# A change to a kernel

A Trainium2 kernel in Tile. Each change is traced through the code before it is run; then its result is given, and at the end why.

## The inputs

From the reference program:

~~~python
D_MODEL = 1024
BATCH = 1
SEQ = 512
DEPTH = 2
GRID_W = 64
CTX_LEN = 256
MIX_W = D_MODEL
FN_W = MIX_W // 4
FN_GROUPS = 4
FN_GD = FN_W // FN_GROUPS
NA_HD = 64
NA_W = 3 * MIX_W // 8
NA_HEADS = NA_W // NA_HD
NA_KH = 8
NA_KW = 16
GLA_HEADS = 4
GLA_V_W = MIX_W - FN_W - NA_W
GLA_DV = GLA_V_W // GLA_HEADS
GLA_QK_W = GLA_V_W // 2
GLA_DK = GLA_QK_W // GLA_HEADS
GLA_RANK = 16
GLA_GATE_NORM = 16.0
GLA_CHUNK = 64
ROPE_BASE = 10000.0
D_FF = ((8 * D_MODEL // 3 + 255) // 256) * 256
N_IN = FN_W + 3 * NA_W + 2 * GLA_QK_W + 2 * GLA_V_W + 2 * GLA_RANK
EPS = 1e-6
kernel_name = "hybrid_fnet_natten_gla_prefix_block"
F32 = jnp.float32
_drawn_inputs = setup_inputs
def setup_inputs(seed: int = 0) -> dict:
    key = jax.random.key(seed)
    ks = jax.random.split(key, 20)
    nrm = lambda k, shape, s: jax.random.normal(k, shape, F32) * s
    return {
        "x": nrm(ks[0], (BATCH, SEQ, D_MODEL), 1.0),
        "c": nrm(ks[1], (BATCH, D_MODEL), 1.0),
        "ctx": nrm(ks[2], (BATCH, CTX_LEN, D_MODEL), 1.0),
        "c_ctx": nrm(ks[3], (D_MODEL,), 1.0),
        "ada_w": nrm(ks[4], (DEPTH, D_MODEL, 6 * D_MODEL), 0.5 * D_MODEL ** -0.5),
        "ada_b": nrm(ks[5], (DEPTH, 6 * D_MODEL), 0.01),
        "norm_mix": 1.0 + nrm(ks[6], (DEPTH, D_MODEL), 0.02),
        "norm_ffn": 1.0 + nrm(ks[7], (DEPTH, D_MODEL), 0.02),
        "w_in": nrm(ks[8], (DEPTH, D_MODEL, N_IN), D_MODEL ** -0.5),
        "fnet_w": nrm(ks[9], (DEPTH, FN_W, FN_W), FN_W ** -0.5),
        "na_q_norm": 1.0 + nrm(ks[10], (DEPTH, NA_HD), 0.02),
        "na_k_norm": 1.0 + nrm(ks[11], (DEPTH, NA_HD), 0.02),
        "na_rpb": nrm(ks[12], (DEPTH, NA_HEADS, 2 * NA_KH - 1, 2 * NA_KW - 1), 0.1),
        "gla_alpha_w": nrm(ks[13], (DEPTH, 2, GLA_RANK, GLA_QK_W), GLA_RANK ** -0.5),
        "gla_alpha_b": nrm(ks[14], (DEPTH, 2, GLA_QK_W), 0.1),
        "gla_o_norm": 1.0 + nrm(ks[15], (DEPTH, GLA_DV), 0.02),
        "w_out": nrm(ks[16], (DEPTH, MIX_W, D_MODEL), MIX_W ** -0.5),
        "ffn_w1": nrm(ks[17], (DEPTH, D_MODEL, D_FF), D_MODEL ** -0.5),
        "ffn_w3": nrm(ks[18], (DEPTH, D_MODEL, D_FF), D_MODEL ** -0.5),
        "ffn_w2": nrm(ks[19], (DEPTH, D_FF, D_MODEL), D_FF ** -0.5),
    }
def setup_inputs(seed=0):
    import zlib
    import numpy as np
    out = dict(_drawn_inputs(seed))
    spreads = {}
    factors = {'ada_b': 3.68,
     'norm_mix': 7.434,
     'norm_ffn': 6.552,
     'na_q_norm': 8.0,
     'na_k_norm': 8.0,
     'na_rpb': 8.0,
     'gla_alpha_b': 7.155,
     'gla_o_norm': 8.0}
    for name, (base, spread) in spreads.items():
        noise = np.random.default_rng([zlib.crc32(name.encode()), seed]).standard_normal(out[name].shape)
        drawn = base * np.exp(spread * noise) if base else spread * noise
        out[name] = __import__('jax').numpy.asarray(drawn.astype(out[name].dtype))
    for name, factor in factors.items():
        out[name] = (out[name] * factor).astype(out[name].dtype)
    return out
~~~

## The kernel

This version passes the check below. Parts that the changes do not touch are left out, as marked.

~~~python
from contextlib import ExitStack
import numpy as np
import concourse.bacc as bacc
import concourse.bass as bass
import concourse.tile as tile
from concourse import mybir
from concourse.bass_utils import run_bass_kernel_spmd
F32 = mybir.dt.float32
F32R = mybir.dt.float32r
U32 = mybir.dt.uint32
AF = mybir.ActivationFunctionType
ALU = mybir.AluOpType
AX = mybir.AxisListType.X
PSUM = bass.MemoryType.PSUM
DM = 1024
KD = 8
TL, TC = 512, 256
DEPTH = 2
NFF = 22
EPS = 1e-6
NEG = -1e30
FF_PARTS = ((0, 8), (8, 15), (15, 22))
def _consts():
    f = np.float32
    c = {}
    c["ident"] = np.eye(128, dtype=f)
    s = np.arange(128)[:, None]
    t = np.arange(128)[None, :]
    same = (s // 64) == (t // 64)
# ... lines 30 to 50 left out
    def dft(L):
        i = np.arange(L)
        th = 2 * np.pi * ((i[:, None] * i[None, :]) % L) / L
        return np.stack([np.cos(th), np.sin(th)]) / np.sqrt(L)
# ... lines 55 to 77 left out
def _layout(inp):
# ... lines 79 to 108 left out
    h["ogain"] = np.tile(a["gla_o_norm"], (1, 4)).reshape(DEPTH, 1, 384)
    w = a["w_out"].reshape(DEPTH, KD, 128, KD, 128)
    h["woa"] = w[:, [5, 6, 7, 0, 1]].transpose(0, 3, 2, 1, 4)
    h["wob"] = w[:, 2:5].transpose(0, 3, 2, 1, 4)
    w = np.stack([a["ffn_w1"], a["ffn_w3"]], 1).reshape(DEPTH, 2, KD, 128, NFF, 128)
    h["w13"] = w.transpose(0, 4, 3, 1, 2, 5)
# ... lines 115 to 118 left out
def hybrid_kernel(tc, d, out, dbg=None):
    nc = tc.nc
    ctx = ExitStack()
    V, S, G, T = nc.vector, nc.scalar, nc.gpsimd, nc.tensor
    def pool(stack, name, side=None, bufs=1, space=None):
        kw = {"space": space} if space is not None else {}
        if side:
            kw["side"] = side
        return stack.enter_context(tc.tile_pool(name=name, bufs=bufs, reuse_waits="tile", **kw))
    uid = [0]
    def mk(p, shape, dt=F32, tag=None, bufs=None):
        uid[0] += 1
        kw = {}
        if bufs:
            kw["bufs"] = bufs
        return p.tile(shape, dt, tag=tag or f"u{uid[0]}", name=f"{tag or 'u'}_{uid[0]}", **kw)
    def dump(name, ap):
        if dbg and name in dbg:
            nc.sync.dma_start(out=dbg[name], in_=ap)
    psp = pool(ctx, "psum", space=PSUM)
    PA = lambda: mk(psp, [128, 512], F32, "a", 3)
    PB = lambda: mk(psp, [128, 512], F32, "b", 2)
    PY = lambda: mk(psp, [128, 512], F32, "y", 1)
    PM = lambda: mk(psp, [128, 512], F32, "m", 2)
    turn = [0]
    def dense(kinds):
        turn[0] += 1
        return {"a": PA, "b": PB, "m": PM, "y": PY}[kinds[turn[0] % len(kinds)]]()
    last_mm = [None]
    def mm(o, l, r, start, stop):
        last_mm[0] = T.matmul(o, lhsT=l, rhs=r, start=start, stop=stop, skip_group_check=True).ins
    def mm3(o, lh, ll, rh, rl, start, stop):
        mm(o, lh, rh, start, False)
        mm(o, ll, rh, False, False)
        mm(o, lh, rl, False, stop)
    def tt(e, o, a, b, op):
        e.tensor_tensor(out=o, in0=a, in1=b, op=op)
    def stt(o, a, s, b, op0, op1):
        V.scalar_tensor_tensor(out=o, in0=a, scalar=s, in1=b, op0=op0, op1=op1)
    def act(o, i, f=AF.Identity, **kw):
        S.activation(out=o, in_=i, func=f, **kw)
    def split(src, h, l, e=V):
        act(h, src, AF.Copy)
        tt(e, l, src, h.bitcast(F32), ALU.subtract)
    cp = pool(ctx, "const", "left")
    def const(name, shape, dt=F32, p=cp):
        t = mk(p, shape, dt)
        nc.sync.dma_start(out=t, in_=d[name])
        return t
# ... lines 168 to 171 left out
    def open_x(name, ctx_too=True):
        st_ = ExitStack()
        xp = pool(st_, f"x{name}", "left")
        x = [(mk(xp, [128, TL]), mk(xp, [128, TC]) if ctx_too else None) for _ in range(KD)][::-1]
        return st_, [a for a, _ in x], [b for _, b in x if ctx_too]
    def load_x(xs, src):
        for k in range(KD):
            nc.sync.dma_start(out=xs[k], in_=src[:, k])
# ... lines 180 to 187 left out
    cth = mk(cp, [128, KD, 2])
    act(cth, cin, AF.Tanh, scale=0.5)
    cu = mk(cp, [128, KD, 2])
    stt(cu, cth, 1.0, cin, ALU.add, ALU.mult)
    V.tensor_scalar(out=c32[:, :, 0:2], in0=cu, scalar1=0.5, scalar2=None, op0=ALU.mult)
    ident = const("ident", [128, 128])
    clock = [0]
    due = {}
    def later(lag, fn):
        due.setdefault(clock[0] + lag, []).append(fn)
    def tick():
        clock[0] += 1
        for fn in due.pop(clock[0], []):
            fn()
    def flush():
        while due:
            tick()
    modT = [mk(cp, [128, 2, 48]) for _ in range(DEPTH)]
    smod = [mk(cp, [128, 2, 2, KD]) for _ in range(DEPTH)]
    def ada_steps(l, qs, rawp, bufs, PS, nk=4, pool_streams=(1,)):
        chunks = [(q, j, h) for q in qs for j in range(4) for h in range(0, KD, nk)]
        wide = 4 if l else 2
        def load(q, j, h):
            w = mk(rawp, [128, nk, 512], F32, "adaw", bufs)
            nc.sync.dma_start(out=w, in_=d["adaw"][3 * l + q - 1, j, :, h:h + nk])
            return w
        nxt = load(*chunks[0])
        for n, (q, j, h) in enumerate(chunks):
            yield
            w, nxt = nxt, None
            both = l + 1 < DEPTH or q == 0
            per = 2 if both else 4
            if h == 0:
                accs = [mk(rawp, [128, 512], F32, "adac", wide) for s in range(2 if both else 1)]
            for i in range(nk):
                k = h + i
                for s, acc in enumerate(accs):
                    cv, start = c32[:, k, s:s + 1], k == 0
                    if s in pool_streams:
                        x = acc if start else w[:, i]
                        act(x, w[:, i], AF.Identity, scale=cv)
                        if not start:
                            tt(G, acc, acc, x, ALU.add)
                    elif start:
                        V.tensor_scalar(out=acc, in0=w[:, i], scalar1=cv, scalar2=None, op0=ALU.mult)
                    else:
                        stt(acc, w[:, i], cv, acc, ALU.mult, ALU.add)
            if h == 0 and j % per == 0:
                sums = []
            if h + nk == KD:
                sums += accs
                while sums and (len(sums) == wide or j % per == per - 1):
                    g0 = 32 * (len(accs) * (j % per + 1) - len(sums))
                    if g0 == 0:
                        sb = mk(rawp, [128, 512], F32, "adas", 1)
                    ps = PS()
                    for i, acc in enumerate(sums):
                        mm(ps[g0 + 32 * i:g0 + 32 * i + 32, :], pick, acc, True, True)
                    act(sb[g0:g0 + 32 * len(sums), :], ps[g0:g0 + 32 * len(sums), :], AF.Copy)
                    sums = []
            if n + 1 < len(chunks):
                nxt = load(*chunks[n + 1])
            if h + nk == KD and j % 2 and (both or j == 3):
                ada_finish(l, q, sb, PS, *((j - 1, 2) if both else (0, 1)))
    def ada_finish(l, q, sb, PS, j0, ns):
        tp, nj = PS(), 4 // ns
        for i in range(4):
            T.transpose(tp[:, 128 * i:128 * i + 128], sb[:, 128 * i:128 * i + 128], ident)
        v = tp.rearrange("p (i j s x) -> p x s i j", i=4, j=nj, s=ns)[:, 0]
        part = slice(16 * q + 4 * j0, 16 * q + 4 * (j0 + nj))
        for s in range(ns):
            tt(V, modT[l][:, s, part].rearrange("p (j i) -> p i j", i=4), v[:, s],
               adab[l][:, part].rearrange("p (j i) -> p i j", i=4), ALU.add)
            if j0 + nj < 4:
                continue
            if q == 0:
                stt(smod[l][:, s, 0], modT[l][:, s, 8:16], 1.0, nmix[l], ALU.add, ALU.mult)
            if q == 2:
                stt(smod[l][:, s, 1], modT[l][:, s, 32:40], 1.0, nffn[l], ALU.add, ALU.mult)
    adab, nmix, nffn = [[mk(cp, [128, n]) for _ in range(DEPTH)] for n in (48, KD, KD)]
    def load_ada_consts(l):
        for lst, nm in ((adab, "adab"), (nmix, "nmix"), (nffn, "nffn")):
            nc.sync.dma_start(out=lst[l], in_=d[nm][l])
    drp = pool(ctx, "scratch", space=bass.MemoryType.DRAM)
    def ada_first(n, rawp, bufs):
        w = mk(rawp, [128, KD, 2, 128], F32, "adaw", bufs)
        nc.sync.dma_start(out=w, in_=d["ada0"][n])
        def products():
            ps = PA()
            for k in range(KD):
                for a in range(2):
                    g = 64 * a + 32 * (k % 2)
                    mm(ps[g:g + 32, 0:128], c32[:, k, :], w[:, k, a], k < 2, k >= KD - 2)
            sb = mk(rawp, [128, 128], F32, "adas", 2)
            act(sb, ps[:, 0:128], AF.Copy)
            return sb
        def finish(sb):
            tp = PA()
            T.transpose(tp[:, 0:128], sb, ident)
            v = tp[:, 0:128].rearrange("p (a r s) -> p s a r", a=2, r=2)
            red = mk(rawp, [128, 2, 2], F32, "adar", 2)
            V.tensor_reduce(out=red, in_=v[:, 0:2], op=ALU.add, axis=AX)
            tt(V, modT[0][:, :, n:16:8], red, adab[0][:, None, n:16:8].to_broadcast([128, 2, 2]), ALU.add)
            stt(smod[0][:, :, 0, n:n + 1], modT[0][:, :, 8 + n:9 + n], 1.0,
                nmix[0][:, None, n:n + 1].to_broadcast([128, 2, 1]), ALU.add, ALU.mult)
        return products, finish
    def norm_add(acc, x, k, tp, e, ps=None):
        part = acc if ps is None else ps
        if k == 0:
            act(part, x, AF.Square)
            return
        sq = mk(tp, [128, TL], F32, "nsq", 2)[:, :x.shape[-1]]
        act(sq, x, AF.Square)
        tt(e, acc if k == KD - 1 else part, part, sq, ALU.add)
    def norm_acc(xs, n, tp, e):
        acc = mk(tp, [128, TL], F32, "nacc", 2)[:, :n]
        for k in range(KD):
            norm_add(acc, xs[k], k, tp, e)
        return acc, n
    def norm_stats(parts, tp):
        return norm_spread(norm_sums(parts, tp), tp)
    def norm_sums(parts, tp, more=None):
        sp, nt, out = PA(), 0, []
        for acc, n in (parts, more) if more else (parts,):
            for t in range(n // 128):
                mm(sp[:, nt + t:nt + t + 1], acc[:, 128 * t:128 * t + 128], ones[:, 0:1], nt + t == 0, True)
            out.append((nt, n))
            nt += n // 128
        ms = mk(tp, [128, 8], F32, "nms", 2)
        V.tensor_scalar(out=ms[:, :nt], in0=sp[:, :nt], scalar1=1.0 / DM, scalar2=EPS, op0=ALU.mult, op1=ALU.add)
        rs = mk(tp, [128, 8], F32, "nrs", 2)
        tt(G, rs[:, :nt], ms[:, :nt], mhalf[:, :nt], ALU.pow)
        out = [(rs[:, c:c + n // 128], n) for c, n in out]
        return out if more else out[0]
    def norm_spread(sums, tp):
        rs, n = sums
        rb = PA()
        for t in range(n // 128):
            dg = mk(tp, [128, 128], F32, "ndg", 4)
            act(dg, ident, AF.Identity, scale=rs[:, t:t + 1])
            mm(rb[:, 128 * t:128 * t + 128], ones, dg, t == 0, True)
        return rb[:, :n]
    def norm_mod(items, tp):
        ts = [mk(tp, [128, TL], F32, "nt", 2)[:, :x.shape[-1]] for x, *_ in items]
        if items[0][4] is None:
            for t_, (x, sc, sh, h, _) in zip(ts, items):
                V.tensor_scalar(out=t_, in0=x, scalar1=sc, scalar2=sh, op0=ALU.mult, op1=ALU.add)
                split(t_, h[:, 0], h[:, 1])
            return
        for t_, (x, sc, sh, h, rb) in zip(ts, items):
            stt(t_, x, sc, rb, ALU.mult, ALU.mult)
            act(h[:, 0], t_, AF.Identity, bias=sh)
        for t_, (x, sc, sh, h, rb) in zip(ts, items):
            stt(h[:, 1], t_, sh, h[:, 0].bitcast(F32), ALU.add, ALU.subtract)
    def wraw(p, src, n, rb, cap):
        r = mk(p, [128, cap], F32, "raw", rb)[:, :n]
        nc.sync.dma_start(out=r, in_=src)
        return r
    def wsplit(p, r, shape, hb, cap, tag="whl", e=V):
        n = int(np.prod(shape))
        hl = mk(p, [128, 2, cap], F32R, tag, hb)
        hh, ll = hl[:, 0, :n], hl[:, 1, :n]
        split(r, hh, ll, e)
        pat = {2: "p (a b) -> p a b", 3: "p (a b c) -> p a b c"}[len(shape)]
        kw = dict(zip("abc", shape))
        return hh.rearrange(pat, **kw), ll.rearrange(pat, **kw)
    def wload(p, src, shape, rb=2, hb=2, cap=None, tag="whl", e=V):
        n = int(np.prod(shape))
        cap = cap or n
        return wsplit(p, wraw(p, src, n, rb, cap), shape, hb, cap, tag, e)
    def lconst(nm, l, shape):
        t = mk(cp, shape, F32, "l_" + nm, 1)
        src = d[nm][l]
        nc.sync.dma_start(out=t, in_=src.to_broadcast(shape) if nm == "ogain" else src)
        return t
    early = 0
    for l in range(DEPTH):
        last = l == DEPTH - 1
        ctx_q = not last
        tiles = [0, 1, 2, 3, 4, 5]
        qtiles = tiles if ctx_q else tiles[2:]
        scr = {n: mk(drp, [TL + TC, 512 if n in "kq" else 384], F32, f"scr_{n}{l}") for n in "kvqg"}
        p1 = ExitStack()
        wp = pool(p1, f"w{l}", "right")
        hp = pool(p1, f"h{l}", "right")
        hc = [mk(hp, [128, 2, TC], F32R) for _ in range(KD)]
        hl = [mk(hp, [128, 2, TL], F32R) for _ in range(KD)]
        nst_ = ExitStack()
        np0 = pool(nst_, f"n{l}", "left")
        def item(xs, hs, s, rb, k):
            return xs[k], smod[l][:, s, 0, k:k + 1], modT[l][:, s, k:k + 1], hs[k], rb
        def modulate(xs, hs, s, rb):
            for k in range(KD):
                norm_mod([item(xs, hs, s, rb, k)], np0)
        def ht(k, part, i):
            if i < 2:
                return hc[k][:, part, 128 * i:128 * i + 128]
            return hl[k][:, part, 128 * i - 256:128 * i - 128]
        def wgroup(src, cols):
            return [wload(wp, src[i], (2, cols), 2, 5, 832, e=(V, V, V, G)[i]) for i in range(4)]
        def token_major(ps, w, i, c0, k):
            wh, wl = w[k // 2]
            mm3(ps, ht(k, 0, i), ht(k, 1, i), wh[:, k % 2, c0:], wl[:, k % 2, c0:], k == 0, k == KD - 1)
        def first_projection():
            ada, raws, w, sb = [], [], [], {}
            def load(n):
                for _ in range(n):
                    ada.append(ada_first(len(ada), np0, 6))
                    if len(ada) == 1:
                        load_ada_consts(0)
                    if len(ada) % 2:
                        raws.append(wraw(wp, d["wg"][l, 0, len(raws)], 768, 2, 832))
            w_split = lambda: w.append(wsplit(wp, raws[len(w)], (2, 384), 5, 832))
            load_x(xc, d["cxt"])
            load(4)
            rs = norm_sums(norm_acc(xl, TL, np0, V), np0, norm_acc(xc, TC, np0, V))
            sb[0] = ada[0][0]()
            ps = {i: p()[:, :384] for i, p in zip((2, 3, 4, 5, 0, 1), (PM, PM, PY, PB, PB, PA))}
            rbs = [mk(np0, [128, n], F32, t, 1) for n, t in ((TL, "rb"), (TC, "rbc"))]
            act(rbs[0], norm_spread(rs[0], np0), AF.Copy)
            act(rbs[1], norm_spread(rs[1], np0), AF.Copy)
            for n in range(KD + 1):
                if n < KD:
                    ada[n][1](sb[n])
                if n + 1 < KD:
                    sb[n + 1] = ada[n + 1][0]()
                if n:
                    for i in (2, 3, 4, 5, 0, 1):
                        token_major(ps[i], w, i, 0, n - 1)
                if n < KD:
                    norm_mod([item(xl, hl, 0, rbs[0], n), item(xc, hc, 1, rbs[1], n)], np0)
                if n % 2 == 0 and n < KD:
                    w_split()
                load(1 if len(ada) < KD else 0)
            return w, ps
        if l == 0:
            w_first, ps_first = first_projection()
            load_ada_consts(1)
            ind = const("ind", [128, 2])
            d64 = const("d64", [128, 2, 128])
        else:
            with tc.high_priority(tc.cur_priority - early):
                rc_ = norm_stats(norm_acc(xc, TC, np0, G), np0)
            accl = norm_acc(xl, TL, np0, V)
            modulate(xc, hc, 1, rc_)
            w_first, ps_first = wgroup(d["wg"][l, 0], 384), {}
            for i in range(2):
                ps_first[i] = dense("mbmby")[:, :384]
                for k in range(KD):
                    token_major(ps_first[i], w_first, i, 0, k)
                accl = norm_spread(accl, np0) if i else norm_sums(accl, np0)
            modulate(xl, hl, 0, accl)
        nst_.close()
        xst.close()
        alpha = lconst("alpha", l, [33, 384])
        nag = lconst("nag", l, [128, 2])
        qg = mk(cp, [128, 1], F32, "qg", 1)
        stt(qg, nag[:, 0:1], 0.125, nag[:, 1:2], ALU.mult, ALU.mult)
        ogb = lconst("ogain", l, [128, 384])
        tp = pool(p1, f"t{l}", "right")
# ... lines 448 to 457 left out
        def group(src, cols, specs, evac, together=0, w=None, ps=None, after=None):
            w = w or wgroup(src, cols)
            ps = ps or {}
            for n, (i, c0) in enumerate(specs):
                if n == len(specs) - together:
                    for m, (j, cj) in enumerate(specs[n:]):
                        ps[j] = dense("mbmbya")[:, :cols - cj]
                    for k in range(KD):
                        for j, cj in specs[n:]:
                            token_major(ps[j], w, j, cj, k)
                if i not in ps:
                    ps[i] = dense("mb" if l == 0 else "mbmby")[:, :cols - c0]
                    for k in range(KD):
# ... lines 471 to 481 left out
        def ev_qk(i, ps):
# ... lines 483 to 506 left out
            def gate_T():
                tps = PA()
                T.transpose(tps[:32, 0:128], ga, ident)
                act(aT[0:32, 128 * i:128 * i + 128], tps[:32, 0:128], AF.Copy)
            later(1, gate_T)
# ... lines 512 to 528 left out
        def gate(i):
            zps = PA()[:, :384]
            mm(zps, aT[:, 128 * i:128 * i + 128], alpha, True, True)
            ab = mk(s1p, [128, 512], F32, "ab", 2 + l)[:, :384]
            act(ab, zps, AF.Abs)
            act(ab, ab, AF.Exp, scale=-1.0)
            act(ab, ab, AF.Ln, bias=1.0)
            stt(glp[i % npad][:, :, 0:48], v3(zps), 0.0, v3(ab), ALU.min, ALU.subtract)
        def decays(i):
            gl, ke = glp[i % npad], kend[i % npad]
            heads = lambda a, dp: a[:, 2 * dp:2 * dp + 2].rearrange("p a b -> p (a b)")
            if i not in qtiles:
                dps = PA()
                for dp in range(4):
                    mm(dps[:, 2 * dp:2 * dp + 2], heads(gl, dp), ind, dp == 0, True)
                act(dec[:, i].rearrange("p a b -> p (a b)"), dps[:, 0:8], AF.Exp, scale=1.0 / 16)
            bs = PA()[:, :384]
            for dr in range(2):
                mm(v3(bs)[:, 4 * dr:4 * dr + 4], tri[:, 2 * dr + 1], gl[:, 4 * dr:4 * dr + 4, 0:48], dr == 0, True)
            ee = mk(s1p, [128, 512], F32, "ab", 2 + l)[:, :384]
            act(ee, bs, AF.Exp, scale=1.0 / 16)
            kb = gqk[i][:, 4:8, 0:48][:, None].to_broadcast([128, 2, 4, 48])
            tt(V, p4(ke), kb, v4(ee), ALU.mult)
            if i in qtiles:
# ... lines 553 to 556 left out
                for a in range(4):
                    T.transpose(raw[:, 128 * a:128 * a + 128], heads(gqk[i], a), ident)
                d3 = lambda a: a.rearrange("p (d a b) -> p d a b", d=2, a=2)
                for dst, sgn, x in ((qT[i], 1.0, raw[:, 0:256]), (kT[i], -1.0, raw[:, 256:512])):
                    eb = mk(s1p, [128, 512], F32, "ab", 2 + l)
                    act(eb, bi, AF.Exp, scale=sgn / 16)
                    x = x.rearrange("p (a b) -> p a b", a=2)[:, None].to_broadcast([128, 2, 2, 128])
                    tt(V, dst.rearrange("p (d a) b -> p d a b", d=2), x, d3(eb), ALU.mult)
# ... lines 565 to 568 left out
        def kvstate(i):
            ke = kend[i % npad]
            kvs = [PA()[:, :384] for _ in range(2)]
            for dp in range(4):
                for ch, kv in enumerate(kvs):
                    rows = slice(64 * ch, 64 * ch + 64)
                    for hh in range(2):
                        h = 2 * (dp % 2) + hh
                        mm(kv[64 * hh:64 * hh + 64, 96 * dp:96 * dp + 96], ke[rows, 2 * dp + hh],
                           gv[i][rows, 96 * h:96 * h + 96], dp == 0, True)
            for ch, kv in enumerate(kvs):
                act(st[2 * i + ch].rearrange("p a b -> p (a b)"), kv, AF.Copy)
# ... lines 581 to 585 left out
        def headnorm(dst, ps):
# ... lines 587 to 590 left out
            V.tensor_scalar(out=ss, in0=ss, scalar1=1.0 / 64, scalar2=EPS, op0=ALU.mult, op1=ALU.add)
            rs = mk(tp, [128, 6], F32, "hrs", 2)
            tt(G, rs, ss, mhalf[:, :6], ALU.pow)
            hps = ps.rearrange("p (h e) -> p h e", h=6)
            tt(V, dst[:, 0:256].rearrange("p (h u e) -> p h u e", h=2, u=2),
               hps[:, 0:2, None].to_broadcast([128, 2, 2, 64]),
               rs[:, 0:2, None, None].to_broadcast([128, 2, 2, 64]), ALU.mult)
            tt(V, dst[:, 256:512].rearrange("p (h e) -> p h e", h=4), hps[:, 2:6],
               rs[:, 2:6, None].to_broadcast([128, 4, 64]), ALU.mult)
        def ev_scr(nm):
            def ev(i, ps):
                dst = mk(tp, [128, 512], F32, "nst", 2)[:, :512 if nm in "kq" else 384]
                if nm in "kq":
                    headnorm(dst, ps)
                elif nm == "v":
                    act(dst, ps, AF.Copy)
                else:
                    th = mk(tp, [128, 384], F32, "hsq", 1)
                    act(th, ps, AF.Tanh, scale=0.5)
                    stt(th, th, 1.0, ps, ALU.add, ALU.mult)
                    tt(G, dst, th, ogb, ALU.mult)
                nc.sync.dma_start(out=scr[nm][128 * i:128 * i + 128], in_=dst)
# ... lines 613 to 615 left out
        def open_outputs():
            assert not due
            s1.close()
            s2p = pool(s2, f"gt{l}", "left")
# ... lines 620 to 631 left out
        def out_tile(n, i):
# ... lines 633 to 636 left out
            def scores_():
                am = [attm[n % 2], attb[n % 2]]
                ats = [PA() for _ in range(2)]
                for dp in range(4):
                    for hh, at in enumerate(ats):
                        r = slice(64 * hh, 64 * hh + 64)
                        mm(at[:, 128 * dp:128 * dp + 128], kT[i][r, dp], qT[i][r, dp], dp == 0, True)
                for hh, at in enumerate(ats):
                    for dr in range(2):
                        V.copy_predicated(am[dr][:, hh], msk[:, dr].bitcast(U32)[:, None].to_broadcast([128, 2, 128]),
                                          at[:, 256 * dr:256 * dr + 256].rearrange("p (a b) -> p a b", a=2))
                tt(G, asum, am[0], am[1], ALU.add)
            def outputs():
# ... lines 650 to 655 left out
                for dr in range(2):
                    for pa in range(2):
                        dp = 2 * dr + pa
                        for ch in range(2):
                            c = 2 * i + ch
                            if c not in prev[dr]:
                                continue
                            for hh, o in enumerate(oo):
# ... lines 664 to 670 left out
                V.tensor_scalar(out=ss, in0=ss, scalar1=4.0 / 96, scalar2=4.0 * 48 * EPS, op0=ALU.mult, op1=ALU.add)
                rs = mk(s2p, [128, 4], F32, "ors", 2)
                tt(G, rs, ss, mhalf[:, :4], ALU.pow)
                for hh in range(2):
                    for pa in range(2):
                        h, j = 2 * pa + hh, 2 * hh + pa
                        sl = slice(96 * h, 96 * h + 96)
                        stt(gv[i][:, sl], oo[hh][:, 96 * pa:96 * pa + 96], rs[:, j:j + 1], gu[:, sl], ALU.mult, ALU.mult)
            later(1, scores_)
            later(2, outputs)
        slot = [0]
        def between():
            m = slot[0]
            slot[0] += 1
            if m == (0, 2)[l]:
                open_outputs()
            n, r = divmod(m - ((0, 2)[l] + (2, 2)[l]), (2, 2)[l])
            if n >= 0 and r == 0 and n < len(qtiles):
                out_tile(n, qtiles[n])
# ... lines 690 to 697 left out
        for m in range(2):
            sl = slice(128 * m, 128 * m + 128)
            for (hs, n) in ((hc, TC), (hl, TL)):
                if hs is hc and not ctx_q:
                    continue
                ps = dense("mb" if l == 0 else "mbmby")[:, :n]
# ... lines 704 to 742 left out
        def tiles_of_heads(p, nm, dst):
            for j in range(6 if nm != "q" or ctx_q else 4):
                dst[j] = mk(p, [128, 384 if nm == "v" else 512], F32, f"{nm}n{j}")
        def load_heads(nm, dst):
            grid = scr[nm][TC:].rearrange("(r c) f -> r c f", r=8)
            for j, t in dst.items():
                if j >= 4:
                    nc.sync.dma_start(out=t, in_=scr[nm][128 * j - 512:128 * j - 384])
                elif nm != "q":
                    nc.sync.dma_start(out=t, in_=grid[:, 16 * j:16 * j + 16])
                elif j < 3:
                    nc.sync.dma_start(out=t, in_=grid[:, 8 + 16 * j:24 + 16 * j])
                else:
                    for g in range(2):
                        nc.sync.dma_start(out=t[64 * g:64 * g + 64], in_=grid[:, 56 * g:56 * g + 8])
        stacks, last_stack = {}, [None]
        def stack(p, pr, t, is_q):
            n = t.shape[-1]
            for hh in range(2):
                for kind in ((2,) if is_q else (0, 1)):
                    u = stacks[pr, hh, kind] = mk(p, [128, n], F32R, f"st{hh}{kind}")
                    for part in range(2):
                        last_stack[0] = nc.sync.dma_start(
                            out=u[64 * part:64 * part + 64].bitcast(F32),
                            in_=t[64 * hh:64 * hh + 64, part if is_q else kind].bitcast(F32)).ins
# ... lines 768 to 772 left out
        def stacks_of_heads():
            for src, gain in ((kn, None), (qn, qg)):
                yield
                kinds = (0, 1) if gain is None else (2,)
                for (j0, nj) in ((0, 4), (4, 2)):
                    if src is qn and j0 and not ctx_q:
                        continue
                    c0 = 128 * j0 if src is qn else (128 * j0 + 256) % 768
                    sl = slice(c0, c0 + 128 * nj)
                    pss = [ps()[:, :128 * nj] for ps in (PB, PA)]
                    for j in range(nj):
                        for hh, ps in enumerate(pss):
                            T.transpose(ps[:, 128 * j:128 * j + 128], src[j0 + j][:, 128 * hh:128 * hh + 128], ident)
                    for hh, ps in enumerate(pss):
                        u = [stacks[0, hh, k][:, sl] for k in kinds]
                        if gain is None:
                            split(ps, u[0], u[1])
                        else:
                            act(u[0], ps, AF.Copy, scale=gain)
                            lo = u[0][64:128]
                            stt(lo, ps[64:128], gain[64:128], lo.bitcast(F32), ALU.mult, ALU.subtract)
        def features_of_heads(p, pr, sp):
# ... lines 795 to 797 left out
            for src, dst, gain in ((kn, kt, None), (qn, qt, qg)):
                for (j0, nj) in ((0, 4), (4, 2)):
                    if src is qn and j0 and not ctx_q:
                        continue
                    c0 = 128 * j0 if src is qn else (128 * j0 + 256) % 768
                    sl = slice(c0, c0 + 128 * nj)
                    ps = PB()[:, :128 * nj]
                    for j in range(nj):
                        T.transpose(ps[:, 128 * j:128 * j + 128], src[j0 + j][:, cols], ident)
                    if gain is None:
                        split(ps, dst[:, 0, sl], dst[:, 1, sl])
                    else:
                        act(dst[:, 0, sl], ps, AF.Copy, scale=gain)
                        stt(dst[:, 1, sl], ps, gain, dst[:, 0, sl].bitcast(F32), ALU.mult, ALU.subtract)
                    if j0 or src is qn and not ctx_q:
                        stack(sp, pr, dst, gain is not None)
                    yield
        gm = lambda s, k: modT[l][:, s, 16 + k:17 + k]
        loaded = []
        def wout(src, nk, streams, kinds, whole=False, split_at=KD, begin=0):
            nb, cap = (KD, 128 * nk) if whole else (2, 640)
            tag = "whl" + "w" * whole
            raw = lambda m: wraw(wop, src[m], 128 * nk, 2, cap)
            part = lambda r: wsplit(wop, r, (nk, 128), nb, cap, tag)
            if whole:
                w = [part(raw(m)) for m in range(KD)]
            else:
                raws = [raw(m) for m in range(2)]
                w = [part(raws[0])]
            early = {}
            for m in range(0, begin, 2):
                yield None, 0
                bank = (PM, PB, PM)[m // 2]()
                for i in range(2):
                    ps = bank[:, 256 * i:256 * i + 256]
                    for j in range(nk - 1):
                        mm3(ps, w[m + i][0][:, j], w[m + i][1][:, j], streams[0][0][j][:, 0], streams[0][0][j][:, 1],
                            i == j == 0, False)
                    early[m + i, 0] = ps, nk - 1
            yield None, 0
            def product(m, n, ys, xs, s):
                wh, wl = w[m]
                ps, j0 = early.pop((m, n), (None, 0))
                ps = dense(kinds)[:, :xs(m).shape[-1]] if ps is None else ps
                for j in range(j0, nk):
                    mm3(ps, wh[:, j], wl[:, j], ys[j][:, 0], ys[j][:, 1], j == 0, j == nk - 1)
                    if j < nk - 1:
                        yield None, ps.shape[-1]
                stt(xs(m), ps, gm(s, m), xs(m), ALU.mult, ALU.add)
            todo = [(m, n) for m in range(split_at) for n in range(len(streams))]
            todo += [(m, n) for n in range(len(streams)) for m in range(split_at, KD)]
            if begin:
                todo[:2 * begin:2], todo[1:2 * begin:2] = todo[:begin], todo[begin:2 * begin]
            for m, n in todo:
                if m == KD - 1:
                    loaded.append(src)
                if m + 1 == len(w) < KD:
                    w.append(part(raws[m + 1]))
                    if m + 2 < KD:
                        raws.append(raw(m + 2))
                yield from product(m, n, *streams[n])
                yield (m, n), streams[n][1](m).shape[-1]
        ya = lambda g, f: [g[:, :, j] for j in range(3)] + f
        both_x = lambda yc, yl: ([(yc, lambda m: xc[m], 1)] if ctx_q else []) + [(yl, lambda m: xl[m], 0)]
        wo = wout(d["woa"][l], 5, both_x(ya(ygc, yfc) if ctx_q else None, ya(ygl, yfl)), "m")
        fst = ExitStack()
        fp = pool(fst, f"f{l}", "right")
        fnw = mk(fp, [128, 2, 256])
        nc.sync.dma_start(out=fnw, in_=d["fnw"][l])
        def to_features(i):
            yt = PB()
            for m in range(3):
                T.transpose(yt[:, 128 * m:128 * m + 128], gv[i][:, 128 * m:128 * m + 128], ident)
            dst, t = (ygc, i) if i < 2 else (ygl, i - 2)
            sl = slice(128 * t, 128 * t + 128)
            split(yt[:, 0:384].rearrange("p (a b) -> p a b", a=3), dst[:, 0, :, sl], dst[:, 1, :, sl])
# ... lines 874 to 886 left out
            def features(t, parts, rows):
                ps = dense("ay")
                for c, z in parts:
                    for k in range(2):
                        mm3(ps[:rows, 256 * c:256 * c + 256], z[k][:, 0, 128 * t:128 * t + rows],
                            z[k][:, 1, 128 * t:128 * t + rows], mw[:, 0, k, 256 * c:256 * c + 256],
                            mw[:, 1, k, 256 * c:256 * c + 256], k == 0 and c == 0, k == 1)
                n = 256 * len(parts)
                a = mk(fp, [128, 2, n], F32R, f"ab{n}", (4 if ctx_q else 2) if n == 512 else 1)
                split(ps[:rows, :n], a[:rows, 0, :n], a[:rows, 1, :n])
                return a
# ... lines 898 to 948 left out
        def load_bias(p, h):
            bias[h] = bi = mk(p, [128, 3, 256], F32, "bias", 2)
            nc.sync.dma_start(out=bi[:, 1:3], in_=d["rpb"][l, h])
            G.memset(bi[:, 0], 0.0)
# ... lines 953 to 970 left out
        def load_streams(ks):
            for k in ks:
                if ctx_q:
                    nc.sync.dma_start(out=xc[k], in_=d["cxt"][:, k])
                nc.sync.dma_start(out=xl[k], in_=(xsrc if l else d["xt"])[:, k])
        load_streams(range(1))
        load_heads("v", vn)
        load_streams(range(1, 3))
        nst = ExitStack()
        np_ = pool(nst, f"na{l}", "left")
        credit = [0.0]
        def fill(us):
            credit[0] += us
            while credit[0] > 0:
                n = next(wo, None)
                if n is None:
                    return
                credit[0] -= n[1] * 3 / 2400
        yl_ = {}
        class Heads:
            def __init__(self, pr):
                self.pr, self.hds = pr, (2 * pr, 2 * pr + 1)
                own = np_ if pr % 2 else nap
                if pr:
                    for h in self.hds:
                        load_bias(own, h)
                    self.prepare = features_of_heads(np_, pr, own)
                self.p, self.pt = {}, {}
            def products(self, b, parts):
                sps = [PA() for _ in self.hds]
                for hh, sp in enumerate(sps):
                    st_ = [stacks[self.pr, hh, i] for i in range(3)]
                    for n, (o, q0, k) in enumerate(parts):
                        for i in range(2):
                            mm(o(sp), st_[2][:, q0:q0 + 128], k(st_[i]), n == i == 0, i == 1)
                return sps
            def scores(self, b):
                if b == 4:
                    parts = [(lambda a, t=t: a[:, 256 * t:256 * t + 256], 512 + 128 * t, lambda k: k[:, 0:256])
                             for t in range(2)]
                elif b == 3:
                    parts = [(lambda a: a[:, 0:384], 384, lambda k: k[:, 0:384]),
                             (lambda a: a[:, 384:512], 384, lambda k: k[:, 640:768])]
                else:
                    cut = ((512, 256, 1), (768, 384, 1), (768, 256, 2))[b]
                    pair = lambda k: k[:, :cut[0]].rearrange("p (a b) -> p a b", b=cut[1])[:, ::cut[2], 0:256]
                    parts = [(lambda a: a.rearrange("p (a b) -> p a b", a=2), 128 * b, pair)]
                for h, sp in zip(self.hds, self.products(b, parts)):
                    (self.local if b < 4 else self.context)(b, h, sp)
            def local(self, b, h, sp):
                mx = mk(np_, [128, 1], F32, "mx", 4)
                s = mk(np_, [128, 512], F32, "s", 2)
                v = 1 if b < 3 else 2
                V.tensor_tensor_reduce(out=s.rearrange("p (a b) -> p a b", a=2),
                                       in0=sp.rearrange("p (a b) -> p a b", a=2),
                                       in1=bias[h][:, 0:v + 1:v], op0=ALU.add, op1=ALU.max,
                                       scale=1.0, scalar=-3e38, accum_out=mx)
                nm = mk(np_, [128, 1], F32, "nm", 4)
                G.tensor_scalar(out=nm, in0=mx, scalar1=-1.0, scalar2=None, op0=ALU.mult)
                p = self.p[b, h] = mk(np_, [128, 512], F32, "p", 4)
                sm = mk(np_, [128, 1], F32, "sml", 4)
                act(p, s, AF.Exp, bias=nm, accum_out=sm)
                rc = mk(np_, [128, 1], F32, "rcl", 4)
                V.reciprocal(out=rc, in_=sm)
                V.tensor_scalar(out=p, in0=p, scalar1=rc, scalar2=None, op0=ALU.mult)
            def context(self, b, h, sp):
                s3 = sp.rearrange("p (a b) -> p a b", a=2)
                nm = mk(np_, [128, 2], F32, "nmx", 4)
                V.tensor_reduce(out=nm, in_=s3, op=ALU.max, axis=AX, negate=True)
                p = self.p[b, h] = mk(np_, [128, 512], F32, "p", 4)
                sm = mk(np_, [128, 2], F32, "sm", 4)
                for t in range(2):
                    act(p[:, 256 * t:256 * t + 256], s3[:, t], AF.Exp, bias=nm[:, t:t + 1], accum_out=sm[:, t:t + 1])
                rc = mk(np_, [128, 2], F32, "rc", 4)
                V.reciprocal(out=rc, in_=sm)
                for t in range(2):
                    V.tensor_scalar(out=p[:, 256 * t:256 * t + 256], in0=p[:, 256 * t:256 * t + 256],
                                    scalar1=rc[:, t:t + 1], scalar2=None, op0=ALU.mult)
            def transposed(self, b):
                for h in self.hds:
                    p, ps = self.p.pop((b, h)), PB()
                    for j in range(4):
                        T.transpose(ps[:, 128 * j:128 * j + 128], p[:, 128 * j:128 * j + 128], ident)
                    pT = self.pt[b, h] = mk(np_, [128, 4, 128], F32, "pT", 3)
                    turn[0] += 1
                    if turn[0] % 2:
                        act(pT.rearrange("p a b -> p (a b)"), ps, AF.Copy)
                    else:
                        V.tensor_copy(pT.rearrange("p a b -> p (a b)"), ps)
            def values(self, b):
                pr, hds = self.pr, self.hds
                PT = {h: self.pt.pop((b, h)) for h in hds}
                if b == 4:
                    yps = PY()
                    for h in hds:
                        hh = h % 2
                        for kt in range(2):
                            mm(yps[64 * hh:64 * hh + 64, 0:256], vn[4 + kt][:, 64 * h:64 * h + 64], PT[h][:, kt::2],
                               kt == 0, kt == 1)
                    split(yps[:, 0:256], ync[pr][:, 0], ync[pr][:, 1])
                    return
                if b == 0:
                    yl_[pr] = PY()
                yps = yl_[pr]
                blks = (4, 5) + ((b, b + 1) if b < 3 else (0, 3))
                for kt in range(4):
                    for h in hds:
                        hh = h % 2
                        mm(yps[64 * hh:64 * hh + 64, 128 * b:128 * b + 128],
                           vn[blks[kt]][:, 64 * h:64 * h + 64], PT[h][:, kt], kt == 0, kt == 3)
                if b < 3:
                    return
                src = yps[:, 0:384].rearrange("p (b r c) -> p r b c", b=3, r=8)
                hi = ynl[pr][:, 0].rearrange("p (r c) -> p r c", r=8)
                lo = ynl[pr][:, 1].rearrange("p (r c) -> p r c", r=8)
                mid = lambda a: a[:, :, 8:56].rearrange("p r (b c) -> p r b c", b=3)
                split(src, mid(hi), mid(lo))
                src = yps[:, 384:512].rearrange("p (g r c) -> p g r c", g=2, r=8)
                edge = lambda a: a.rearrange("p r (g c) -> p g r c", g=8)[:, 0::7]
                split(src, edge(hi), edge(lo))
        half = lambda ts, h: [t[..., 256 * h:256 * h + 256] for t in ts]
        streams = both_x(ync, ynl) if ctx_q else [(half(ynl, h), lambda m, h=h: xl[m][:, 256 * h:256 * h + 256], 0) for h in range(2)]
        wb = wout(d["wob"][l], 3, streams, "mbmya", not ctx_q, 6 if ctx_q else 0, 0 if ctx_q else 4)
        nb = 5 if ctx_q else 4
        units = [(pr, b) for pr in range(3) for b in range(nb)]
        pairs, ahead = {0: Heads(0)}, []
        with tc.manual_schedule(engines={mybir.EngineType.PE}):
            for n in range(len(units) + 1):
                if n < len(units):
                    pr, b = units[n]
                    pairs[pr].scores(b)
                if n:
                    pq, c = units[n - 1]
                    pairs[pq].transposed(c)
                if n == len(units) and not ctx_q:
                    for _ in wo:
                        pass
                if loaded and not ahead:
                    ahead.append(next(wb))
                if n == len(units) and not ctx_q:
                    next(wb)
                if n < len(units) and b == 0 and pr < 2:
                    pairs[pr + 1] = Heads(pr + 1)
                fill(2.4 if ctx_q else 2.3)
                if pr < 2 and n < len(units):
                    for _ in range((1, 1, 1, 1, 0)[b]):
                        next(pairs[pr + 1].prepare, None)
                if n == nb - 1:
                    with tc.issue_after(last_stack[0]):
                        load_streams(range(3, KD))
                if n:
                    pairs[pq].values(c)
            for _ in wo:
                pass
            if not ctx_q:
                for _ in range(1):
                    next(wb)
        nst.close()
        nst_ = ExitStack()
        np0 = pool(nst_, f"fn{l}", "left")
        accs = [mk(np0, [128, TL], F32, "nacc", 2)[:, :st_[1](0).shape[-1]] for st_ in streams]
        bank = PA()
        sums_ps = (bank[:, 0:256], None) if ctx_q else (bank[:, 0:256], bank[:, 256:512])
        with tc.manual_schedule(engines={mybir.EngineType.PE}):
            since = 0
            for mn, _ in wb:
                if mn is None:
                    continue
                m, n = mn
                norm_add(accs[n], streams[n][1](m), m, np0, V if sums_ps[n] is not None else G, sums_ps[n])
                if mn == (1, 0):
                    early_w = tc.cur_priority
                if since == (1 if ctx_q else 2):
                    sums = norm_sums((accs[0], accs[0].shape[-1]), np0)
                if since == (2 if ctx_q else 5):
                    rb = norm_spread(sums, np0)
                since += bool(since) or mn == (KD - 1, 0)
        yst.close()
        p4_ = ExitStack()
        hp = pool(p4_, f"fh{l}", "right")
        tp = pool(p4_, f"ft{l}", "right")
        gpool = pool(p4_, f"fg{l}", "right")
        wp = pool(p4_, f"fw{l}", "right")
        hl = [mk(hp, [128, 2, TL], F32R) for _ in range(KD)]
        hc = [mk(hp, [128, 2, TC], F32R) for _ in range(KD)] if ctx_q else None
        def modulate(xs, hs, s, rb):
            for k in range(KD):
                norm_mod([(xs[k], smod[l][:, s, 1, k:k + 1], modT[l][:, s, 24 + k:25 + k], hs[k], rb)], np0)
        def fload(src, n, e=V):
            return wload(wp, src, (n, 128), 3, (6 if last else 5), 1024, e=e)
        def w13(u, es=(V, V)):
            return [fload(d["w13"][l, u, :, wi], KD, es[wi]) for wi in range(2)]
        if ctx_q:
            first, second = (TC, xc, hc, 1, slice(0, TC)), (TL, xl, hl, 0, slice(0, TL))
        else:
            first, second = [(256, half(xl, h), half(hl, h), 0, slice(256 * h, 256 * h + 256)) for h in range(2)]
        with tc.high_priority(tc.cur_priority - early_w):
            W_first = [w13(u, (G, G)) for u in range(2)]
        modulate(*first[1:4], rb)
        acc = accs[1], accs[1].shape[-1]
        W_first += [w13(u) for u in range(2, 2)]
        if not last:
            xsrc = mk(drp, [128, KD, TL], F32, f"xs{l}")
        adst = ExitStack()
        steps = iter(())
        streams = ([(TC, hc, xc, 1)] if ctx_q else []) + [(TL, hl, xl, 0)]
        ALL = "abmaybma"
        def up_psum(n):
            if n == TL:
                return dense(ALL), dense(ALL)
            bank = dense(ALL)
            return bank[:, :n], bank[:, n:2 * n]
        def up_k(n, ps, w, wi, hs, k):
            wh, wl = w[wi]
            mm3(ps[wi], wh[:, k], wl[:, k], hs[k][:, 0], hs[k][:, 1],
                k == 0 and (wi == 0 or n == TL), k == KD - 1)
        def gate_up(ps, g):
            n = g.shape[-1]
            t_ = mk(tp, [128, n], F32, f"ft{n}", 2)
            act(t_, ps[0], AF.Tanh, scale=0.5)
            stt(t_, t_, 1.0, ps[0], ALU.add, ALU.mult)
            stt(t_, t_, 0.5, ps[1], ALU.mult, ALU.mult)
            split(t_, g[:, 0], g[:, 1])
        def gated(n):
            gs[n].append(mk(gpool, [128, 2, n], F32R, f"g{n}", 16 if last else 8))
            return gs[n][-1]
        for pi, (f0, f1) in enumerate(FF_PARTS):
            gs = {n: [] for n, _, _, _ in streams}
            for f in range(f0, f1, 1 if pi else 2):
                pair = [f] if pi else [f, f + 1]
                W = W_first if f == 0 else [w13(u) for u in pair]
                if f == 0:
                    gt = {s: [gated(n) for _ in pair] for n, _, _, s in streams}
                    for n, xs, hs, s, sl in (first, second):
                        PS = [up_psum(n) for _ in pair]
                        outer = xs is second[1] or last
                        js = [range(2)] if xs is second[1] else [(j,) for j in range(2)]
                        for jj in js:
                            for ks in [(k,) for k in range(KD)] if outer else [range(KD)]:
                                if last and xs is first[1] and jj[0] and ks[0] == 4:
                                    rb = norm_spread(sums, np0)
                                for j in jj:
                                    for wi in range(2):
# ... lines 1214 to 1221 left out
                else:
                    for n, hs, xs, s in streams:
                        for w in W:
                            ps = up_psum(n)
# ... lines 1226 to 1229 left out
                if f == 0:
                    nst_.close()
                    adp = pool(adst, f"ad{l}", "left")
                    if not last:
                        steps = ada_steps(l + 1, (0, 1, 2), adp, 2, PA, 2)
                for _ in pair + pair:
                    next(steps, None)
            nf = f1 - f0
            final = pi == len(FF_PARTS) - 1
            todo = [(mc, st_) for mc in range(4) for st_ in streams]
            if final and ctx_q:
                todo[5:7] = todo[6:4:-1]
            W = {}
            for mc, (n, hs, xs, s) in todo:
                if mc not in W:
                    W[mc] = [fload(d[f"w2{pi}"][l, mc, :, mi], nf) for mi in range(2)]
                for mi in range(2):
# ... lines 1247 to 1265 left out
_OUT = (128, KD, TL)
def kernel(**inputs):
    arrays = _layout(inputs)
    nc = bacc.Bacc("TRN2", target_bir_lowering=False, num_devices=1)
    d = {n: nc.dram_tensor(f"in_{n}", a.shape, F32, kind="ExternalInput").ap() for n, a in arrays.items()}
    out = nc.dram_tensor("out_t", _OUT, F32, kind="ExternalOutput").ap()
    with tile.TileContext(nc, schedule_with_timeline_sim=True) as tc:
        hybrid_kernel(tc, d, out)
    r = run_bass_kernel_spmd(nc, [{f"in_{n}": a for n, a in arrays.items()}], core_ids=[0])
    o = r.results[0]["out_t"]
    return np.ascontiguousarray(o.transpose(2, 1, 0).reshape(1, TL, DM))
~~~

## The check

Each version is built for the chip and then run in the instruction-level simulator with its race detector on. The run must end, and the outputs must be finite and agree with the reference within bounds. A version can fail by a data race, a semaphore race, a deadlock, NaN or inf, wrong values, a read of memory that it has not written, or a refusal by the build. The simulator fills memory that was never written with NaN and refuses most reads of bytes that still belong to an earlier tile. Tile gives a tile its slot at its first write; tiles of one tag take their slots in the order in which the code first writes them, while other ready work may be reordered; a deadlock over slots is found when the kernel is built.

## Change 1, to the kernel above

~~~diff
--- before.py
+++ after.py
@@ -1090,7 +1090,7 @@
                 split(src, edge(hi), edge(lo))
         half = lambda ts, h: [t[..., 256 * h:256 * h + 256] for t in ts]
         streams = both_x(ync, ynl) if ctx_q else [(half(ynl, h), lambda m, h=h: xl[m][:, 256 * h:256 * h + 256], 0) for h in range(2)]
-        wb = wout(d["wob"][l], 3, streams, "mbmya", not ctx_q, 6 if ctx_q else 0, 0 if ctx_q else 4)
+        wb = wout(d["wob"][l], 3, streams, "mbmya", not ctx_q, 4 if ctx_q else 0, 0 if ctx_q else 4)
         nb = 5 if ctx_q else 4
         units = [(pr, b) for pr in range(3) for b in range(nb)]
         pairs, ahead = {0: Heads(0)}, []
~~~

### Trace

1. The diff has one hunk. In `wb = wout(...)`, the `split_at` argument falls from 6 to 4 when `ctx_q` is true, which is layer 0 only. It touches the order of `todo` in `wout`, and through it the life of the split weights (tag `whl`), the raw weights (tag `raw`), the dense PSUM banks, and the `(m, n)` sequence seen by the norm loop. Layer 1 still passes 0 with `whole=True`.

2. Settings in layer 0. `whole` is False, so `nb, cap = (2, 640)`, the tag is `"whl"`, and `begin` is 0. `part` calls `wsplit(wop, r, (nk, 128), nb, cap, tag)`, which makes `hl = mk(p, [128, 2, cap], F32R, tag, hb)` with `hb` = 2. Two slots therefore exist for split weights.

3. Order before. `todo` was (0,0),(0,1)...(5,0),(5,1),(6,0),(7,0),(6,1),(7,1). Only w[6] and w[7] live across the stream change, which is exactly two slots. Order after: (0,0),(0,1)...(3,0),(3,1), then (4,0),(5,0),(6,0),(7,0), then (4,1),(5,1),(6,1),(7,1). Every pair still appears once: 8 + 8 = 16.

4. First trips. At (0,0), `m + 1 == len(w) < KD` is 1 == 1, so w[1] is split and raw 2 is loaded. At (1,0), w[2] is split. It takes the slot of w[0], whose last reader is (0,1), already issued. No problem arises here.

5. Middle trips. At (3,0), w[4] takes the slot of w[2], last read by (2,1). At (4,0), w[5] takes the slot of w[3], last read by (3,1). Both readers come earlier, so the waits can be met.

6. At (5,0), `len(w)` is 6, so w[6] is split. Two slots hold w[4] and w[5]. Is w[4] finished? `product(4, 1)` executes `wh, wl = w[m]` with m = 4 and reads those same tiles, and it stands after (7,0) in `todo`. The list `w` is never reloaded, so w[4] is needed until then. The first write of w[6], `act(h, src, AF.Copy)` inside `split`, therefore waits for the matmuls of (4,1).

7. Can (4,1) run ahead of (6,0) and free the slot? The loop `for mn, _ in wb` stands inside `tc.manual_schedule(engines={mybir.EngineType.PE})`, so the matmuls keep the order of the code: (4,0),(5,0),(6,0),(7,0),(4,1). The matmuls of (6,0) read w[6]. The cycle is: split of w[6] waits for the release of w[4]; that release waits for (4,1) on TensorE; (4,1) stands behind (6,0); (6,0) waits for the split of w[6]. The Trainium skill also gives that MATMULs start and complete in program order, and only LDWEIGHTS may be pulled ahead, so the hardware offers no escape.

8. Does the consumer start the generator elsewhere, outside that block? In layer 0, `ahead.append(next(wb))` advances only to the `yield None, 0` before `todo`. All products come from the later loop. With `begin` 0 nothing is put in `early`, so no product of (4,1) is done beforehand.

9. Would the release wait be avoided if the slot were overwritten early? That would need a dependence to be dropped; the slot is granted only after all accessors of w[4], so the write blocks instead of corrupting. w[7] at (6,0) has the same trouble with w[5], last read by (5,1).

10. Raw ring: raw 7 is loaded at (5,0) after w[6] is split, and takes the slot of raw 5, whose readers are the splits of w[5]. That ring alone closes; it only stalls behind the split of w[6].

11. Norm loop. For each stream `norm_add` still sees k = 0..7 in order. `since` becomes 1 after (7,0), `norm_sums` is called at (4,1) and `norm_spread` at (5,1), both after the context accumulator is complete. `early_w` is still set at (1,0). Values would be unchanged were the order executable.

12. PSUM: each product takes one `dense("mbmya")` bank and its `stt` evacuates it right after the last step. `bank = PA()` holds one of three "a" slots as before. Nothing here is added to the pressure.

13. Weighing: arithmetic, residual updates and norm timing survive. The one fault is four split weights kept alive in two slots, in a fixed TensorE order. It is met on every schedule, in layer 0, when w[6] first needs a slot. The forecast is a deadlock over slots, found when the kernel is built.

Verdict before the run: it deadlocks (chance of passing: 3 in 100).

### Result

The version deadlocked.

~~~text
DeadlockException: Deadlock detected!
Tile whl_1152_5324 (needed by I-5325, InstActivation from kernel.py::159) is waiting for a slot of tag 'whl' of pool 'fw0' (bufs=5); all of that tag's slots are held by whl_1097_4955, whl_1099_4960, whl_1101_4965, whl_1103_4970, whl_1150_5319.
Tile whl_1057_4800 (needed by I-4801, InstActivation from kernel.py::159) is waiting for a slot of tag 'whl' of pool 'wo0' (bufs=2); all of that tag's slots are held by whl_1047_4748, whl_1053_4781.
Tile raw_1177_5596 (needed by I-5597, InstDMACopy from kernel.py::344) is waiting for a slot of tag 'raw' of pool 'fw0' (bufs=3); all of that tag's slots are held by raw_1151_5322, raw_1153_5327, raw_1155_5332.
If the tiles on a line above must be live at the same time, raise bufs= for their tag or give some of them another tag.
  line 1272, in kernel: with tile.TileContext(nc, schedule_with_timeline_sim=True) as tc:
~~~

## Trying a fix

Steps 6 and 7 found it: `whl_1057_4800` is the split of w[6], and the two `wo0` slots are held by w[4] and w[5], `whl_1047_4748` and `whl_1053_4781`. The repair must end their lives before stream 1; reloading adds no slot space.

~~~diff
--- before.py
+++ after.py
@@ -856,4 +856,6 @@
                     if m + 2 < KD:
                         raws.append(raw(m + 2))
+                if n and m >= split_at and not whole:
+                    w[m] = part(raw(m))
                 yield from product(m, n, *streams[n])
                 yield (m, n), streams[n][1](m).shape[-1]
~~~

With the reload, w[4] ends at (4,0) and w[5] at (5,0), so w[6] and w[7] get their slots; the new w[4] takes the slot of w[6] after (6,0), and so on. Each wait points backward in TensorE order. Space totals and values stay the same. Four more loads and splits join the queues; the remaining risk is another ordering fault after (7,0) that the first deadlock hid. Chance of passing: 88 in 100.

The patched version passed the check.

The run confirms that reloading w[4] to w[7] for stream 1 cures the deadlock for the check; the patched version was not run on a chip. The order with `split_at` 4 stays, but w[4] to w[7] are now loaded and split once for each stream; only w[0] to w[3] still share one split. "The repair must end their lives" overstates: two more slots, where `nb, cap = (2, 640)` stands, would also hold the four weights if SBUF has room, which no run tested.

## Why change 1 failed

The deciding rule comes from the code and the message: when a tile is first written, it and the earlier tiles of its tag that cannot be released before it is used, here because of the fixed TensorE order, may not number more than the tag's bufs. Before the change, `split_at` 6 kept to this rule. Only w[6] and w[7] crossed the stream change, and (4,1) and (5,1) came before the splits that took the slots of w[4] and w[5].

On a chip. The build stops while the instructions are being ordered, so no program exists and nothing reaches a chip.

The trace in hindsight. The forecast was right, and by the right cause; steps 6 and 7 decided it.

Step 10 is false where it says of raw 7 "it only stalls behind the split of w[6]". Raw 7 takes the slot of raw 5, which the split of w[5] frees; that split is not blocked, and the message shows no waiting `raw` tile in `wo0`.

Step 12 overstates with "Nothing here is added to the pressure": `norm_spread` now takes its `PA()` bank at (5,1), so in the order of the code `rb` is live across (6,1) and (7,1), where before it came after the last product. No PSUM tile appears in the message, and the patched version keeps this order and passes.

To carry over. When work is reordered, count at each first write of a tile the earlier tiles of its tag whose last use must now come after a use of the new tile, as in a fixed engine order. Those tiles and the new one together may not exceed the bufs of the tag.
